# A change to a kernel

A Trainium2 kernel in Tile. Each change is traced through the code before it is run; then its result is given, and at the end why.

## The inputs

From the reference program:

~~~python
D_MODEL = 1024
BATCH = 1
SEQ = 1024
DEPTH = 1
D_MIX = D_MODEL
ATT_WIDTH = D_MIX // 2
POOL_WIDTH = D_MIX - ATT_WIDTH
HEAD_DIM = 64
N_HEADS = ATT_WIDTH // HEAD_DIM
IDX_HEADS = 4
IDX_DIM = 64
IDX_ROPE_DIM = 32
INDEX_TOPK = 256
POOL_WINDOWS = (2, 4, 8, 16)
N_POOL_GROUPS = len(POOL_WINDOWS)
POOL_CH = POOL_WIDTH // N_POOL_GROUPS
D_FF = 2816
ROPE_THETA = 10000.0
NORM_EPS = 1e-6
Q_BLOCK = 128
IN_SPLITS = (ATT_WIDTH, ATT_WIDTH, ATT_WIDTH, IDX_HEADS * IDX_DIM, IDX_DIM, IDX_HEADS, POOL_WIDTH)
IN_COLS = sum(IN_SPLITS)
kernel_name = "hybrid_dsa_multiscale_pool_macaron"
_drawn_inputs = setup_inputs
def setup_inputs(seed: int = 0) -> dict:
    key = jax.random.key(seed)
    ks = jax.random.split(key, 20)
    f32 = jnp.float32
    def nrm(k, shape, fan_in):
        return jax.random.normal(k, shape, f32) * fan_in ** -0.5
    def gain(k, shape):
        return 1.0 + 0.02 * jax.random.normal(k, shape, f32)
    L = DEPTH
    return {
        "x": jax.random.normal(ks[0], (BATCH, SEQ, D_MODEL), f32),
        "ffn1_norm": gain(ks[1], (L, D_MODEL)),
        "ffn1_w_gate": nrm(ks[2], (L, D_MODEL, D_FF), D_MODEL),
        "ffn1_w_up": nrm(ks[3], (L, D_MODEL, D_FF), D_MODEL),
        "ffn1_w_down": nrm(ks[4], (L, D_FF, D_MODEL), D_FF),
        "mix_norm": gain(ks[5], (L, D_MODEL)),
        "w_in": nrm(ks[6], (L, D_MODEL, IN_COLS), D_MODEL),
        "q_norm": gain(ks[7], (L, HEAD_DIM)),
        "k_norm": gain(ks[8], (L, HEAD_DIM)),
        "pool_w": nrm(ks[9], (L, N_POOL_GROUPS, POOL_CH, POOL_CH), POOL_CH),
        "pool_scale": 0.5 + 0.05 * jax.random.normal(ks[10], (L, POOL_WIDTH), f32),
        "w_out": nrm(ks[11], (L, D_MIX, D_MODEL), D_MIX),
        "ffn2_norm": gain(ks[12], (L, D_MODEL)),
        "ffn2_w_gate": nrm(ks[13], (L, D_MODEL, D_FF), D_MODEL),
        "ffn2_w_up": nrm(ks[14], (L, D_MODEL, D_FF), D_MODEL),
        "ffn2_w_down": nrm(ks[15], (L, D_FF, D_MODEL), D_FF),
    }
def setup_inputs(seed=0):
    import zlib
    import numpy as np
    out = dict(_drawn_inputs(seed))
    spreads = {}
    factors = {'ffn1_norm': 5.196, 'mix_norm': 5.07, 'q_norm': 8.0, 'k_norm': 8.0, 'ffn2_norm': 7.59}
    for name, (base, spread) in spreads.items():
        noise = np.random.default_rng([zlib.crc32(name.encode()), seed]).standard_normal(out[name].shape)
        drawn = base * np.exp(spread * noise) if base else spread * noise
        out[name] = __import__('jax').numpy.asarray(drawn.astype(out[name].dtype))
    for name, factor in factors.items():
        out[name] = (out[name] * factor).astype(out[name].dtype)
    return out
~~~

## The kernel

This version passes the check below. Parts that the changes do not touch are left out, as marked.

~~~python
from contextlib import ExitStack, nullcontext
import numpy as np
import concourse.bass as bass
import concourse.tile as tile
from concourse import mybir
from concourse.masks import make_identity
from concourse._compat import with_exitstack
F32 = mybir.dt.float32
F32R = mybir.dt.float32r
BF16 = mybir.dt.bfloat16
I32 = mybir.dt.int32
AF = mybir.ActivationFunctionType
ALU = mybir.AluOpType
AX = mybir.AxisListType
S = 1024
D = 1024
DFF = 2816
HALF = 512
NK = D // 128
NF = DFF // 128
NH = 8
HD = 64
NEG = -1e30
DIAG = -1e38
TOPK = 256
EPS = 1e-6
C_Q, C_K, C_V, C_I, C_U = 0, 512, 1024, 1536, 1860
N_I = 324
HIGH = 10_000_000
NPIECE = 56
@with_exitstack
def hybrid_layer(ctx: ExitStack, tc: tile.TileContext, x, ffn1_norm, ffn1_w_gate, ffn1_w_up,
# ... lines 33 to 35 left out
    sb = ctx.enter_context(tc.tile_pool(name="sb", bufs=1))
    pp = ctx.enter_context(tc.tile_pool(name="pp", bufs=1, space=bass.MemoryType.PSUM))
    dr = ctx.enter_context(tc.tile_pool(name="dr", bufs=1, space=bass.MemoryType.DRAM))
    BUFS = {"XA": 4, "XB": 4, "x8": 4, "w": 5, "qm": 2, "a": 4, "bw": 3, "R": 4, "sc": 4, "mk": 6, "t": 2,
            "st": 4, "sel": 1, "sm": 3, "st2": 1}
    PBUFS = {"fg": 3, "pv": 1, "ba": 2, "bt": 2}
    uid = [0]
    def t(tag, shape, dt=F32, role=None):
        uid[0] += 1
        return sb.tile(shape, dt, name=f"{role or tag}{uid[0]}", tag=tag, bufs=BUFS.get(tag, 1))
    def bank(tag, role=None):
        uid[0] += 1
        return pp.tile([128, 512], F32, name=f"{role or tag}{uid[0]}", tag=tag, bufs=PBUFS[tag])
    def f(ap):
        return ap.bitcast(F32)
    last_pe = [None]
    last_sp = [None]
    last_raw = [None]
    def mm(o, lhs, rhs, start, stop, goes_on=False):
        last_pe[0] = nc.tensor.matmul(o, lhs, rhs, start=start, stop=stop, skip_group_check=goes_on).ins
    def turn(o, src):
        last_pe[0] = nc.tensor.transpose(o, src, ident).ins
    def mm3(o, lh, ll, rh, rl, start, stop):
        mm(o, lh, rh, start, False)
        mm(o, lh, rl, False, False)
        mm(o, ll, rh, False, stop)
    ident = sb.tile([128, 128], F32, name="ident")
    make_identity(nc, ident)
    diag = sb.tile([128, 128], F32, name="diag")
    gains = sb.tile([128, 3, NK], F32, name="gains")
    pscale = sb.tile([128, 4], F32, name="pscale")
    gqk = sb.tile([128, 2, 2, HD], F32, name="gqk")
    ki = sb.tile([128, S], F32R, name="ki")
    wi = sb.tile([128, 8, 4], F32, name="wi")
    halo = sb.tile([128, 4, 16], F32, name="halo")
    mhalf = sb.tile([128, 8], F32, name="mhalf")
    nc.vector.memset(mhalf, -0.5)
    nc.vector.memset(halo, 0.0)
    q_dr = [dr.tile([4, 2, 128, 2, 256], F32, name=f"q_dr{h}") for h in range(2)]
    qi_dr = [[dr.tile([4, HD, 2, 128], F32, name=f"qi_dr{h}_{i}") for i in range(4)] for h in range(2)]
    k_dr = dr.tile([4, 128, 2, S], F32, name="k_dr")
    v_dr = dr.tile([S, NH, 2, HD], F32, name="v_dr")
    m_dr = [dr.tile([NK, 128, 2, HALF], F32, name=f"m_dr{h}") for h in range(2)]
    x_dr = [dr.tile([HALF, D], F32, name=f"x_dr{h}") for h in range(2)]
    a_dr = dr.tile([NF, 128, S], F32, name="a_dr")
    p_dr = [dr.tile([128, 2, 512], F32, name=f"p_dr{i}") for i in range(NPIECE)]
    xs = [None, None]
    def new_x(h):
        xs[h] = [t("x8", [128, 2, D]) for _ in range(2)]
    def x_at(h, i):
        return xs[h][i // 2][:, i % 2]
    def load_x(h, n=2):
        new_x(h)
        for i in range(0, 4, n):
            r0 = h * HALF + i * 128
            nc.sync.dma_start(xs[h][i // 2][:, i % 2:i % 2 + n],
                              x[0, r0:r0 + n * 128].rearrange("(i p) c -> p i c", p=128))
    def park_x(h):
        for i in range(2):
            nc.sync.dma_start(x_dr[h][i * 256:(i + 1) * 256].rearrange("(i p) c -> p i c", p=128), xs[h][i])
    def fetch_x(h):
        new_x(h)
        for i in range(2):
            nc.sync.dma_start(xs[h][i], x_dr[h][i * 256:(i + 1) * 256].rearrange("(i p) c -> p i c", p=128))
    def bcast(ap, n):
        return bass.AP(tensor=ap.tensor, offset=ap.offset, ap=[[0, 128], [1, n]])
    def load_gains():
        for i, g in enumerate((ffn1_norm, mix_norm, ffn2_norm)):
            nc.sync.dma_start(gains[:, i], g[0].rearrange("(k p) -> p k", p=128))
    def load_consts():
        nc.sync.dma_start(diag, c_diag)
        nc.sync.dma_start(pscale, pool_scale[0].rearrange("(g p) -> p g", p=128))
        for i, g in enumerate((q_norm, k_norm)):
            nc.sync.dma_start(gqk[:, i, 0], bcast(g, HD))
            nc.sync.dma_start(gqk[:, i, 1, :32], bcast(g[0, 32:], 32))
            nc.sync.dma_start(gqk[:, i, 1, 32:], bcast(g[0, :32], 32))
    def rstd_of(ss, n, width):
        r = t("st", [128, 8])
        nc.gpsimd.tensor_scalar(r[:, :n], ss, 1.0 / width, EPS, op0=ALU.mult, op1=ALU.add)
        nc.gpsimd.tensor_tensor(r[:, :n], r[:, :n], mhalf[:, :n], op=ALU.pow)
        return r
    def normed(h, i, tag="sc"):
        xi = t(tag, [128, D])
        junk = t("mk", [128, D], BF16)
        ss = t("st", [128, 8])
        nc.scalar.activation(junk, x_at(h, i), AF.Square, accum_out=ss[:, :1])
        r = rstd_of(ss[:, :1], 1, D)
        nc.vector.tensor_scalar(xi, x_at(h, i), r[:, :1], None, op0=ALU.mult)
        return xi
    def normed_in_place(h, i):
        xi = x_at(h, i)
        junk = t("mk", [128, D], BF16)
        ss = t("st", [128, 8])
        nc.scalar.activation(junk, xi, AF.Square, accum_out=ss[:, :1])
        r = rstd_of(ss[:, :1], 1, D)
        nc.vector.tensor_scalar(xi, xi, r[:, :1], None, op0=ALU.mult)
        return xi
    def norm_transposed(h, which, region, home="sc", tags=("ba", "bt")):
        hT = [t("X" + region, [128, 4, HALF], F32R) for j in range(4)]
        xn = []
        for i in range(4):
            xn.append(normed(h, i, home))
            yield 2.5
        for k in range(NK):
            ps = bank(tags[k % 2])
            for i in range(4):
                turn(ps[:, i * 128:(i + 1) * 128], xn[i][:, k * 128:(k + 1) * 128])
            hi, lo = hT[k // 4][:, k % 4], hT[2 + k // 4][:, k % 4]
            g = gains[:, which, k:k + 1]
            nc.scalar.activation(hi, ps, AF.Copy, scale=g)
            nc.vector.scalar_tensor_tensor(lo, ps, g, f(hi), op0=ALU.mult, op1=ALU.subtract)
            yield 0.8
        return [hT[k // 4][:, k % 4] for k in range(NK)], [hT[2 + k // 4][:, k % 4] for k in range(NK)]
    def split(hi, lo, src, eng):
        nc.scalar.copy(hi, src)
        eng.tensor_sub(lo, src, f(hi))
    def rows(ap, n0, n1, c0, c1):
        return ap[0, n0 * 128:n1 * 128, c0:c1].rearrange("(k p) c -> p k c", p=128)
    def mixer_pieces():
        for which in range(3):
            for k in range(NK):
                yield rows(w_in, k, k + 1, (C_Q, C_K, C_V)[which], (C_Q, C_K, C_V)[which] + 512)
        for k in range(NK):
            yield rows(w_in, k, k + 1, C_I, C_I + N_I)
        for g in range(4):
            for kk in range(2):
                yield rows(w_in, 4 * kk, 4 * kk + 4, C_U + g * 128, C_U + (g + 1) * 128)
        for k in range(NK):
            for c in range(2):
                yield rows(w_out, k, k + 1, c * 512, (c + 1) * 512)
    P_QKV, P_I, P_U, P_O = 0, 24, 32, 40
    pieces = enumerate(mixer_pieces())
    def make_piece():
        i, src = next(pieces, (None, None))
        if src is None:
            return
        a, b = src.shape[1:]
        raw = t("mk", [128, 512], role="praw")
        nc.sync.dma_start(raw[:, :a * b].rearrange("p (a b) -> p a b", a=a), src)
        part = [t("mk", [128, 512], F32R, "p") for _ in range(2)]
        with tc.high_priority(offset=HIGH):
            split(part[0][:, :a * b], part[1][:, :a * b], raw[:, :a * b], nc.gpsimd)
        for l in range(2):
            nc.sync.dma_start(p_dr[i][:, l, :a * b], f(part[l][:, :a * b]))
    def get_piece(i, n=512):
        w = t("bw", [128, 2, 512], F32R)
        last_sp[0] = nc.sync.dma_start(f(w[:, :, :n]), p_dr[i][:, :, :n]).ins
        return w[:, :, :n]
    def norm_blocks(which):
        small = iter(["R"] * 4 + ["bw"] * 3 + ["a"] * 4 + ["sc"])
        def operand(p):
            if p in "1267":
                x = t("XA" if p in "12" else "XB", [128, 4, HALF], F32R, "B")
                return [x[:, k] for k in range(4)]
            x = [t(next(small), [128, 2, HALF], F32R, "B") for _ in range(2)]
            return [x[k // 2][:, k % 2] for k in range(4)]
        B = {p: (operand(p), operand(p)) for p in "1267543"}
        def turned(h, k):
            ps = bank("bt" if k % 2 else "ba")
            for i in range(4):
                turn(ps[:, i * 128:(i + 1) * 128], xn[i][:, k * 128:(k + 1) * 128])
            return ps, gains[:, which, k:k + 1]
        xn = [normed_in_place(0, i) for i in range(4)]
        for k in range(NK):
            ps, g = turned(0, k)
            hi, lo = (b[k % 4] for b in B["12"[k // 4]])
            nc.scalar.activation(hi, ps, AF.Copy, scale=g)
            nc.vector.scalar_tensor_tensor(lo, ps, g, f(hi), op0=ALU.mult, op1=ALU.subtract)
        yield B
        xn = [normed_in_place(1, i) for i in range(4)]
        b22, t1 = ([t(tag, [128, 2, 512], role=role) for _ in range(2)] for tag, role in (("qm", "b22"), ("w", "t1")))
        b22, t1 = ([x[k // 2][:, k % 2] for k in range(4)] for x in (b22, t1))
        t3 = []
        for k in range(4):
            ps, g = turned(1, 4 + k)
            nc.scalar.activation(b22[k], ps, AF.Copy, scale=g)
            ps, g = turned(1, k)
            nc.vector.scalar_tensor_tensor(t1[k], ps, g, f(B["1"][0][k]), op0=ALU.mult, op1=ALU.subtract)
            t3.append(t("mk", [128, 512], role="t3"))
            nc.vector.scalar_tensor_tensor(t3[k], ps, g, b22[k], op0=ALU.mult, op1=ALU.subtract)
            nc.gpsimd.tensor_sub(t1[k], t1[k], f(B["1"][1][k]))
        for k in range(4):
            split(B["5"][0][k], B["5"][1][k], t1[k], nc.vector)
        for k in range(4):
            split(B["7"][0][k], B["7"][1][k], t3[k], nc.vector)
        yield
        for k in range(4):
            nc.gpsimd.tensor_sub(t1[k], b22[k], t1[k])
            split(B["6"][0][k], B["6"][1][k], t1[k], nc.vector)
        for k in range(4):
            split(B["3"][0][k], B["3"][1][k], b22[k], nc.vector)
        for k in range(4):
            nc.vector.tensor_sub(b22[k], f(B["2"][0][k]), t1[k])
            nc.gpsimd.tensor_add(b22[k], b22[k], f(B["2"][1][k]))
            split(B["4"][0][k], B["4"][1][k], b22[k], nc.vector)
        yield
    def first_blocks(W, tags):
        out = {}
        for p, k in (("1", 0), ("2", 4)):
            raw = t("t", [128, 4, 128], role="raw0")
            nc.sync.dma_start(raw, rows(W, k, k + 4, 0, 128))
            out[p] = t(tags[k // 4], [128, 2, 4, 128], F32R, "w0")
            with tc.high_priority(offset=HIGH):
                split(out[p][:, 0], out[p][:, 1], raw, nc.vector)
        return out
    def quad(W, j, which="1675243"):
        raw = t("x8", [128, NK, 256])
        for k in range(0, NK, 4):
# ... lines 244 to 257 left out
        return out
    def product(o, w, b, first):
        for k in range(4):
            mm(o, w[:, 0, k], b[0][k], first and k == 0, False, not first)
            mm(o, w[:, 0, k], b[1][k], False, False, not first)
            mm(o, w[:, 1, k], b[0][k], False, k == 3, not first)
# ... lines 264 to 273 left out
        home = {"1": 0, "2": 0, "6": 1, "7": 2, "4": 2, "5": 3, "3": 3}
        done = set()
        def finish(c, src):
            if gate:
                nc.scalar.activation(g[c], src, AF.Silu)
            else:
                nc.vector.scalar_tensor_tensor(g[c], src, 0.5, g[c], op0=ALU.mult, op1=ALU.mult)
                ff, col = 2 * j + int(c[0]) - 1, (int(c[1]) - 1) * HALF
                nc.sync.dma_start(a_out[ff, :, col:col + HALF], g[c])
        def c22():
            nc.vector.tensor_add(u3, u3, b[3])
            finish("22", u3)
        def add21():
            nc.vector.tensor_add(c21, u2, b[2])
            finish("21", c21)
        def add12():
            nc.vector.tensor_add(u2, u2, b[3])
            finish("12", u2)
# ... lines 292 to 311 left out
    def expand(which, wg, wu, a_out, each=None):
        state = {}
        load_x(0, 1)
        load_gains()
        early = [first_blocks(wg, ("w", "w")), first_blocks(wu, ("w", "sc"))]
        load_x(1, 1)
        stages = norm_blocks(which)
        B = next(stages)
        nxt = None
        for j in range(NF // 2):
            steps = [None, None]
            if j == 0:
                for n in range(2):
                    steps[n] = blocks(n == 0, 0, state, a_out)
                    steps[n]("1", early[n], B)
                    steps[n]("2", early[n], B)
                next(stages)
                nxt = quad(wg, 0, "57634")
                next(stages)
            for up in range(2):
                w = nxt
                step = steps[up] or blocks(not up, j, state, a_out)
                order = "57634" if j == 0 else "1675243"
                for n, p in enumerate(order):
                    if n == len(order) - 1:
                        if not up:
                            nxt = quad(wu, j, "57634" if j == 0 else "1675243")
                        elif j + 1 < NF // 2:
                            nxt = quad(wg, j + 1)
                    step(p, w, B)
            if each is not None:
                for _ in range(6):
                    each()
    GROUPS = [range(k, min(k + 4, NF)) for k in range(0, NF, 4)]
    subs = [(nc.vector,)]
    nsplit = [0]
    def split_shared(hi, lo, src):
        nsplit[0] += 1
        with tc.high_priority(offset=HIGH):
            split(hi, lo, src, subs[0][nsplit[0] % len(subs[0])])
    def down_weights(wd, gr, c):
# ... lines 353 to 360 left out
        return wts
    def down_group(h, gr, acts, wd, scale, done=None):
        n = len(gr)
        for c in range(2):
            cols = slice(c * 512, (c + 1) * 512)
            wts = down_weights(wd, gr, c)
            for i in range(4):
# ... lines 368 to 380 left out
                yield 0.68 * n
    def down(h, a_in, wd):
        for gr in GROUPS:
            n = len(gr)
            raw = t("XB", [128, 4, 512], role="rawa")
            nc.sync.dma_start(raw[:, :n], a_in[gr[0]:gr[0] + n, :, h * HALF:(h + 1) * HALF].rearrange("k p c -> p k c"))
            acts = []
            for j in range(n):
                a = t("a", [128, 2, 512], F32R)
                split_shared(a[:, 0], a[:, 1], raw[:, j])
                acts.append(a)
            yield from down_group(h, gr, acts, wd, 1.0)
    def ffn(h, hT, wg, wu, wd, done):
        hi, lo = hT
        def expand2(ff, W):
            wts = []
            for k0 in range(0, NK, 4):
                raw = t("R", [128, 4, 256], role="rawe")
                last_raw[0] = nc.sync.dma_start(raw, rows(W, k0, k0 + 4, ff * 128, (ff + 2) * 128)).ins
                wts.append(raw)
            for e in range(2):
                ps = bank("fg")
                for k0 in range(0, NK, 4):
                    w = t("w", [128, 2, 4, 128], F32R)
                    split_shared(w[:, 0], w[:, 1], wts[k0 // 4][:, :, e * 128:(e + 1) * 128])
                    for k in range(4):
                        mm3(ps, w[:, 0, k], w[:, 1, k], hi[k0 + k], lo[k0 + k], k0 + k == 0, k0 + k == NK - 1)
                yield ps
        pend = None
        for gr in GROUPS:
            acts = []
            for ff in range(gr[0], gr[-1] + 1, 2):
                s2 = []
                for pg in expand2(ff, wg):
                    s = t("t", [128, 512], role="silu")
                    with tc.high_priority(offset=HIGH):
                        nc.scalar.activation(s, pg, AF.Silu)
                    s2.append(s)
                    yield 5.4
                if pend is not None:
                    yield from down_group(*pend)
                    pend = None
                for s, pu in zip(s2, expand2(ff, wu)):
                    a = t("a", [128, 2, 512], F32R)
                    with tc.high_priority(offset=HIGH):
                        nc.vector.tensor_mul(s, s, pu)
                        nc.scalar.copy(a[:, 0], s)
                        subs[0][-1].tensor_sub(a[:, 1], s, f(a[:, 0]))
                    acts.append(a)
                    yield 5.4
            pend = (h, gr, acts, wd, 0.5, done)
        yield from down_group(*pend)
    def out_proj(h, region, last):
        mt = {}
        for k in (4, 5, 6, 7, 0, 1, 2):
            if k % 2 == 0:
                pair = t("X" + region, [128, 2, 2, HALF], F32R)
                n = 1 if k == 2 else 2
                nc.gpsimd.dma_start(pair[:, :n].rearrange("p k l c -> p k (l c)"),
                                    m_dr[h][k:k + n].rearrange("k p l c -> p k (l c)"))
            mt[k] = [pair[:, k % 2, l] for l in range(2)]
        mt[3] = last
        for c in range(2):
            banks = [bank(tag, "op") for tag in ("ba", "ba", "bt", "bt")]
            for n, k in enumerate((4, 5, 6, 7, 0, 1, 2, 3)):
                with tc.issue_after(last_raw[0]) if c == 0 and n >= 3 else nullcontext():
                    wt = get_piece(P_O + 2 * k + c)
                hi, lo = mt[k]
                for i in range(4):
                    tok = slice(i * 128, (i + 1) * 128)
                    mm3(banks[i], hi[:, tok], lo[:, tok], wt[:, 0], wt[:, 1], n == 0, n == NK - 1)
                if c == 0 and n == 5:
                    with tc.issue_after(last_sp[0]):
                        fetch_x(h)
                yield 0.0
            for i in range(4):
                xo = x_at(h, i)[:, c * 512:(c + 1) * 512]
                nc.vector.tensor_add(xo, banks[i], xo)
            yield 1.0
    def proj(hT, first, n, rounds=(("ba", "ba", "bt", "bt"),)):
        hi, lo = hT
        banks = []
        for tags in rounds:
            some = [bank(tag, "pj") for tag in tags]
            for k in range(NK):
                wt = get_piece(first + k, n)
                for i, b in enumerate(some, len(banks)):
                    tok = slice(i * 128, (i + 1) * 128)
                    mm3(b[:, :n], hi[k][:, tok], lo[k][:, tok], wt[:, 0], wt[:, 1], k == 0, k == NK - 1)
            banks += some
        return banks
    def rope_tables(h):
        cs = t("mk", [128, 4, 2, HD])
        nc.sync.dma_start(cs, c_rope[h])
        return cs
    def index_proj(h, hT, cs):
        banks = proj(hT, P_I, N_I)
        for i in range(4):
            g = 4 * h + i
            s = t("sc", [128, D])
            nc.scalar.copy(s[:, 512:512 + N_I], banks[i][:, :N_I])
            r = s[:, 512:832].rearrange("p (h d) -> p h d", d=HD)
            o = s[:, 0:320].rearrange("p (h d) -> p h d", d=HD)
            m = t("mk", [128, 512])[:, :160].rearrange("p (h d) -> p h d", d=32)
            sh = [128, 5, 2, 16]
            cv = cs[:, i, 0].rearrange("p (a b two) -> p a b two", a=2, two=2)[:, :, :, 0]
            cv = cv[:, None].to_broadcast(sh)
            ns = cs[:, i, 1].rearrange("p (a b two) -> p a b two", a=2, two=2)[:, :, :, 0]
            nc.vector.tensor_mul(o[:, :, 0:32].rearrange("p h (a b) -> p h a b", a=2),
                                 r[:, :, 0:32].rearrange("p h (a b) -> p h a b", a=2), cv)
            nc.vector.tensor_mul(m[:, :, 0:16], r[:, :, 16:32], ns[:, 0:1].to_broadcast([128, 5, 16]))
            nc.vector.tensor_mul(m[:, :, 16:32], r[:, :, 0:16], ns[:, 1:2].to_broadcast([128, 5, 16]))
            nc.vector.tensor_add(o[:, :, 0:32], o[:, :, 0:32], m)
            nc.scalar.copy(o[:, :, 32:64], r[:, :, 32:64])
            nc.scalar.copy(s[:, 320:384], s[:, 256:320])
            nc.scalar.mul(wi[:, g], s[:, 832:836], 2.0 ** -4)
            ps = bank("pv", "it")
            for j in range(3):
                turn(ps[:, j * 128:(j + 1) * 128], s[:, j * 128:(j + 1) * 128])
            q2 = t("mk", [128, 2, 2, 128], F32R)
            pq = ps[:, :256].rearrange("p (a c) -> p a c", a=2)
            nc.scalar.copy(q2[:, :, 0], pq)
            nc.vector.tensor_sub(q2[:, :, 1], pq, f(q2[:, :, 0]))
            nc.sync.dma_start(qi_dr[h][i].rearrange("(a h) d l c -> (h d) a (l c)", a=2),
                              f(q2).rearrange("p a l c -> p a (l c)"))
            k2, pk = ki[:, g * 128:(g + 1) * 128], ps[:, 256:384]
            nc.scalar.copy(k2, pk)
            nc.vector.tensor_sub(k2[64:], pk[64:], f(k2[64:]))
            yield 3.0
    def qk_proj(h, hT, cs, which):
        banks = proj(hT, P_QKV + 8 * which, 512)
        for i in range(4):
            s = t("sc", [128, D], role="qk")
            tab = t("st2", [128, 2, HD])
            nc.gpsimd.tensor_mul(tab, gqk[:, which], cs[:, i])
            n = s[:, 512:].rearrange("p (h d) -> p h d", d=HD)
            o = s[:, :512].rearrange("p (h d) -> p h d", d=HD)
            with tc.high_priority(offset=HIGH):
                nc.scalar.copy(s[:, 512:], banks[i])
            nc.scalar.activation(s[:, :512], s[:, 512:], AF.Square)
            ss = t("st", [128, 8])
            nc.vector.reduce_sum(ss, o, axis=AX.X)
            r = rstd_of(ss, 8, HD)
            nc.vector.tensor_mul(n, n, r[:, :, None].to_broadcast([128, NH, HD]))
            m = t("mk", [128, 512], role="qm").rearrange("p (h d) -> p h d", d=HD)
            nc.vector.tensor_mul(o, n, tab[:, 0:1].to_broadcast([128, NH, HD]))
            nc.gpsimd.tensor_mul(m[:, :, 0:32], n[:, :, 32:64], tab[:, 1:2, 0:32].to_broadcast([128, NH, 32]))
            nc.gpsimd.tensor_mul(m[:, :, 32:64], n[:, :, 0:32], tab[:, 1:2, 32:64].to_broadcast([128, NH, 32]))
            nc.vector.tensor_add(o, o, m)
            pt = bank("pv", "qt")
            for p in range(4):
                turn(pt[:, p * 128:(p + 1) * 128], s[:, p * 128:(p + 1) * 128])
            hi, lo = t("mk", [128, 512], F32R), t("mk", [128, 512], F32R)
            nc.scalar.copy(hi, pt)
            nc.vector.tensor_sub(lo, pt, f(hi))
            for l, v in enumerate((hi, lo)):
                if which:
                    dst = k_dr[:, :, l, h * HALF + i * 128:h * HALF + (i + 1) * 128]
                else:
                    dst = q_dr[h][:, i // 2, :, l, i % 2 * 128:(i % 2 + 1) * 128]
                nc.sync.dma_start(dst.rearrange("a p c -> p a c"), f(v).rearrange("p (a c) -> p a c", a=4))
            yield 0.0
    def v_proj(h, hT):
        banks = proj(hT, P_QKV + 16, 512)
        for i in range(4):
            hi, lo = t("mk", [128, 512], F32R), t("mk", [128, 512], F32R)
            nc.scalar.copy(hi, banks[i])
            nc.vector.tensor_sub(lo, banks[i], f(hi))
            for l, v in enumerate((hi, lo)):
                nc.sync.dma_start(v_dr[h * HALF + i * 128:h * HALF + (i + 1) * 128, :, l], f(v).rearrange("p (h d) -> p h d", d=HD))
            yield 0.0
    def pool_mixer(h, hT):
        hi, lo = hT
        tiles = []
        for g in range(4):
            ps = bank("bt", "pu")
            for kk in range(2):
                wt = get_piece(P_U + 2 * g + kk).rearrange("p l (a b) -> p l a b", a=4)
                for k in range(4):
                    mm3(ps, wt[:, 0, k], wt[:, 1, k], hi[4 * kk + k], lo[4 * kk + k],
                        kk == 0 and k == 0, kk == 1 and k == 3)
            pwt = t("mk", [128, 144])
            pw, count = pwt[:, :128], pwt[:, 128:]
            nc.sync.dma_start(pw, pool_w[0, g])
            nc.sync.dma_start(count, bcast(c_count[0, g * 16:], 16))
            po = bank("pv", "po")
            ut = t("sc", [128, D])
            nc.scalar.copy(ut[:, 16:528], ps)
            nc.scalar.copy(ut[:, 0:16], halo[:, g])
            nc.scalar.copy(halo[:, g], ut[:, 512:528])
            win = 2 << g
            for c in range(2):
                u = ut[:, 256 * c:256 * c + 272]
                bufs = [ut[:, 528:800], t("mk", [128, 512])[:, :272]]
                cur, w, b = u, 1, 0
                while w < win:
                    nxt = bufs[b]
                    nc.gpsimd.tensor_add(nxt[:, 2 * w - 1:], cur[:, 2 * w - 1:], cur[:, w - 1:272 - w])
                    cur, w, b = nxt, 2 * w, 1 - b
                o = bufs[b]
                if h == 0 and c == 0:
                    nc.vector.tensor_mul(cur[:, 16:32], cur[:, 16:32], count)
                    nc.vector.scalar_tensor_tensor(o[:, 32:], cur[:, 32:], 1.0 / win, u[:, 32:],
                                                   op0=ALU.mult, op1=ALU.subtract)
                    nc.vector.tensor_sub(o[:, 16:32], cur[:, 16:32], u[:, 16:32])
                else:
                    nc.vector.scalar_tensor_tensor(o[:, 16:], cur[:, 16:], 1.0 / win, u[:, 16:],
                                                   op0=ALU.mult, op1=ALU.subtract)
                mm(po[:, 256 * c:256 * c + 256], pw, o[:, 16:], True, True)
            m = t("sc", [128, 2, 512], F32R)
            nc.scalar.activation(m[:, 0], po, AF.Copy, scale=pscale[:, g:g + 1])
            nc.vector.scalar_tensor_tensor(m[:, 1], po, pscale[:, g:g + 1], f(m[:, 0]),
                                           op0=ALU.mult, op1=ALU.subtract)
            nc.sync.dma_start(m_dr[h][4 + g], f(m))
            yield 0.0
    def scores(h, i, sc):
        g = 4 * h + i
        n2 = (g // 2 + 1) * 256
        qi = t("qm", [128, 4, 256], F32R)
        for l in range(2):
            nc.gpsimd.dma_start(qi[l * 64:(l + 1) * 64], qi_dr[h][i].rearrange("h d l c -> d h (l c)"))
        for c0 in range(0, n2, 512):
            cw = min(512, n2 - c0)
            o = sc[:, c0:c0 + cw]
            for hd in range(4):
                b = bank("ba")
                for l in range(2):
                    mm(b[:, :cw], qi[:, hd, l * 128:(l + 1) * 128], ki[:, c0:c0 + cw], l == 0, l == 1)
                w = wi[:, g, hd:hd + 1]
                if hd == 0:
                    nc.vector.tensor_scalar(o, b[:, :cw], 0.0, w, op0=ALU.max, op1=ALU.mult)
                else:
                    r = t("mk", [128, 512])
                    nc.scalar.activation(r[:, :cw], b[:, :cw], AF.Relu)
                    nc.vector.scalar_tensor_tensor(o, r[:, :cw], w, o, op0=ALU.mult, op1=ALU.add)
                yield 0.55
        d = sc[:, g * 128:(g + 1) * 128]
        nc.vector.scalar_tensor_tensor(d, diag, DIAG, d, op0=ALU.mult, op1=ALU.add)
    def top_masks(h, tiles, sc, masks):
        m = len(tiles)
        ns = [(4 * h + i + 1) * 128 for i in tiles]
        d = m // 2
        dve, act = slice(0, d), slice(d, m)
        st = t("sel", [128, 8, 4], I32)
        c, cx, taken = (st[:, i, :m] for i in range(3))
        cnt, th, t1, mag, goal = (f(st[:, i, :m]) for i in range(3, 8))
        def count(j, op, thr):
            nc.vector.tensor_scalar(masks[j][:, :ns[j]], sc[j][:, :ns[j]], thr, None, op0=op, op1=ALU.add,
                                    accum_out=cnt[:, j:j + 1])
        def counted(op, thr):
            for j in range(m):
                count(j, op, thr[:, j:j + 1])
        for j in range(m):
            count(j, ALU.is_ge, 0.0)
            nc.vector.memset(goal[:, j:j + 1], float(TOPK) if j < d else float(2 * TOPK - ns[j]))
        nc.vector.tensor_scalar(taken, cnt, float(TOPK), None, op0=ALU.is_ge)
        nc.vector.memset(c[:, dve], -1)
        nc.vector.memset(cx[:, dve], 0)
        nc.vector.memset(c[:, act], 0x7FFFFFFF)
        nc.vector.memset(cx[:, act], -0x80000000)
        nc.vector.copy_predicated(c, taken, cx)
        nc.vector.tensor_scalar(c, c, 1 << 30, None, op0=ALU.bitwise_xor)
        for bit in range(30, -1, -1):
            for j in range(d, m):
                nc.scalar.activation(masks[j][:, :ns[j]], sc[j][:, :ns[j]], AF.Sign, bias=f(c[:, j:j + 1]),
                                     accum_out=cnt[:, j:j + 1])
            if bit:
                nc.vector.tensor_scalar(cx, c, 1 << (bit - 1), None, op0=ALU.bitwise_xor)
            for j in range(d):
                count(j, ALU.is_ge, f(c[:, j:j + 1]))
            nc.vector.tensor_tensor(taken, cnt, goal, op=ALU.is_lt)
            nc.vector.scalar_tensor_tensor(c, taken, bit, cx if bit else c, op0=ALU.logical_shift_left,
                                           op1=ALU.bitwise_xor)
            yield 0.0
        nc.vector.tensor_scalar(th[:, act], f(c[:, act]), -1.0, None, op0=ALU.mult)
        nc.vector.tensor_copy(th[:, dve], f(c[:, dve]))
        nc.vector.tensor_scalar(t1, th, -1.0, None, op0=ALU.mult)
        nc.vector.tensor_max(mag, th, t1)
        nc.vector.scalar_tensor_tensor(t1, mag, 0.625 * 2.0 ** -23, th, op0=ALU.mult, op1=ALU.add)
        counted(ALU.is_ge, t1)
        nc.vector.tensor_scalar(taken, cnt, float(TOPK), None, op0=ALU.is_ge)
        nc.vector.copy_predicated(th, taken, t1)
        nc.vector.scalar_tensor_tensor(th, mag, 2.0 ** -126, th, op0=ALU.is_ge, op1=ALU.mult)
        counted(ALU.is_gt, th)
        nc.vector.tensor_scalar(cnt, cnt, -2.0, 2.0 * TOPK, op0=ALU.mult, op1=ALU.add)
        for j in range(m):
            n, n2 = ns[j], (ns[j] + 255) // 256 * 256
            e, k, s = t("mk", [128, S], BF16)[:, :n], masks[j][:, :n], sc[j][:, :n]
            nc.vector.tensor_scalar(e, s, th[:, j:j + 1], None, op0=ALU.is_equal)
            nc.vector.tensor_tensor_scan(s, e, e, 0.0, op0=ALU.add, op1=ALU.add)
            nc.vector.scalar_tensor_tensor(e, s, cnt[:, j:j + 1], e, op0=ALU.is_le, op1=ALU.mult)
            nc.vector.tensor_add(k, k, e)
            nc.vector.tensor_scalar(k, k, 0.0, NEG, op0=ALU.is_equal, op1=ALU.mult)
            if n2 > n:
                nc.gpsimd.memset(masks[j][:, n:n2], NEG)
            yield 0.0
    def causal_mask(i, m):
        if i:
            nc.gpsimd.memset(m[:, :128], 0.0)
        else:
            nc.gpsimd.memset(m[:, 128:256], NEG)
        nc.vector.tensor_scalar(m[:, i * 128:(i + 1) * 128], diag, NEG, None, op0=ALU.mult)
    def attention(h, masks, region):
        n_k = (h + 1) * HALF
        def load_kv(hp):
# ... lines 686 to 693 left out
        def load_q(hp, ql):
            qt = t("qm", [128, 2, 512], F32R)
            src = q_dr[h][hp, ql].rearrange("(a d) l c -> d a (l c)", a=2)
            for l in range(2):
                nc.gpsimd.dma_start(qt[l * 64:(l + 1) * 64], src)
            return qt.rearrange("p a (l c) -> p a l c", l=2)
# ... lines 700 to 722 left out
        slot = [0]
# ... lines 724 to 746 left out
        for hp in range(4):
            ks, vt = load_kv(hp)
            mo = t("mk", [128, HALF], role="o")
            for ql in range(2):
                nk = 512 * h + 256 * ql + 256
                qt = load_q(hp, ql)
                for hd in range(2):
# ... lines 754 to 757 left out
                    last = ql == 1 and hd == 1
                    def pend(hd=hd, ql=ql, nk=nk, sm=sm, vt=vt, mo=mo, hp=hp, last=last):
                        values(hd, ql, nk, sm, vt, mo)
                        if last:
                            parts = [t("mk", [128, HALF], F32R, "mo") for _ in range(2)]
                            split(parts[0], parts[1], mo, nc.gpsimd)
                            if hp == 3:
                                return parts
                            for l in range(2):
                                nc.sync.dma_start(m_dr[h][hp, :, l], f(parts[l]))
        last = pend()
        yield 14.0 if h else 4.0
        return last
    def both(a, b, ratio, want):
        due = 0.0
        for _ in a:
            yield want
            due += ratio
            while due >= 1.0:
                due -= 1.0
                w = next(b, None)
                if w is not None:
                    yield w
        yield from b
    def chain(*parts):
        for p in parts:
            yield from p
    strict = [False]
    LAG = 2
    def fill(main, other):
        due, marks = 0.0, []
        while True:
            try:
                due += next(main)
            except StopIteration as e:
                return e.value
            marks.append(last_pe[0])
            mark = marks[max(0, len(marks) - 1 - LAG)]
            while due > 0.0:
                with tc.issue_after(mark) if strict[0] else nullcontext():
                    got = next(other, None)
                due = 0.0 if got is None else due - got
    def rest(other):
        for _ in other:
            pass
    def mixer(h, region):
        hT = yield from norm_transposed(h, 1, region)
        park_x(h)
        cs = rope_tables(h)
        yield from index_proj(h, hT, cs)
        masks = t("x8", [128, 4, S], BF16)
        masks = [masks[:, i] for i in range(4)]
        todo = [i for i in range(4) if 4 * h + i >= 2]
        sc = {}
        for n, i in enumerate(todo):
            if h and n < 2:
                sc[i] = t("sc", [128, S])
            else:
                if n % 2 == 0:
                    two = t("x8" if h else "XB", [128, 2, S])
                sc[i] = two[:, n % 2]
        for i in todo:
            yield from scores(h, i, sc[i])
        for i in range(4):
            if i not in todo:
                causal_mask(i, masks[i])
        yield from both(chain(pool_mixer(h, hT), qk_proj(h, hT, cs, 1), qk_proj(h, hT, cs, 0), v_proj(h, hT)),
                        top_masks(h, todo, [sc[i] for i in todo], [masks[i] for i in todo]), *((2.2, 10.0) if h else (3.5, 3.0)))
        strict[0] = True
        last = yield from attention(h, masks, region)
        yield from out_proj(h, region, last)
    expand(0, ffn1_w_gate, ffn1_w_up, a_dr, make_piece)
    load_x(0)
    load_x(1)
    load_consts()
    rest(down(0, a_dr, ffn1_w_down))
    other = down(1, a_dr, ffn1_w_down)
    fill(mixer(0, "A"), other)
    hT0 = fill(norm_transposed(0, 2, "A"), other)
    strict[0] = False
    w2 = (ffn2_w_gate, ffn2_w_up, ffn2_w_down)
    rest(other)
    other = ffn(0, hT0, *w2, out)
    fill(mixer(1, "B"), other)
    hT1 = fill(norm_transposed(1, 2, "B"), other)
    rest(other)
    rest(ffn(1, hT1, *w2, out))
def _consts():
    pos = np.arange(S, dtype=np.float32)
    inv = np.float32(10000.0) ** (-np.arange(32, dtype=np.float32) / np.float32(32))
    ang = (pos[:, None] * inv[None, :].astype(np.float32)).astype(np.float32)
    c, s = np.cos(ang).astype(np.float32), np.sin(ang).astype(np.float32)
    tab = np.stack([np.concatenate([c, c], 1), np.concatenate([-s, s], 1)], 1)
    rope = np.ascontiguousarray(tab.reshape(2, 4, 128, 2, HD).transpose(0, 2, 1, 3, 4))
    diag = np.triu(np.ones((128, 128), np.float32), 1)
    cnt = np.stack([1.0 / np.minimum(np.arange(16) + 1, 2 << g) for g in range(4)]).astype(np.float32)
    return {"rope": rope, "diag": diag, "count": cnt.reshape(1, 64)}
_INS = ["x", "ffn1_norm", "ffn1_w_gate", "ffn1_w_up", "ffn1_w_down", "mix_norm", "w_in", "q_norm", "k_norm",
        "pool_w", "pool_scale", "w_out", "ffn2_norm", "ffn2_w_gate", "ffn2_w_up", "ffn2_w_down"]
_OUTS = [((1, 1024, 1024), "float32")]
def kernel(**inputs):
    import concourse.bacc as bacc
    from concourse.bass_utils import run_bass_kernel_spmd
    nc = bacc.Bacc("TRN2", target_bir_lowering=False, num_devices=1)
    arrays, args = {}, []
    given = {n: np.ascontiguousarray(inputs[n]) for n in _INS}
    given.update(_consts())
    for n, a in given.items():
        arrays[f"in_{n}_dram"] = a
        args.append(nc.dram_tensor(f"in_{n}_dram", a.shape, mybir.dt.from_np(a.dtype), kind="ExternalInput").ap())
    for i, (shape, dtype) in enumerate(_OUTS):
        args.append(nc.dram_tensor(f"out_{i}_dram", shape, mybir.dt.from_np(np.dtype(dtype)),
                                   kind="ExternalOutput").ap())
    with tile.TileContext(nc, schedule_with_timeline_sim=True) as tc:
        hybrid_layer(tc, *args)
    r = run_bass_kernel_spmd(nc, [arrays], core_ids=[0])
    return r.results[0]["out_0_dram"]
~~~

## The check

Each version is built for the chip and then run in the instruction-level simulator with its race detector on. The run must end, and the outputs must be finite and agree with the reference within bounds. A version can fail by a data race, a semaphore race, a deadlock, NaN or inf, wrong values, a read of memory that it has not written, or a refusal by the build. The simulator fills memory that was never written with NaN and refuses most reads of bytes that still belong to an earlier tile. Tile gives a tile its slot at its first write; tiles of one tag take their slots in the order in which the code first writes them, while other ready work may be reordered; a deadlock over slots is found when the kernel is built.

## Change 1, to the kernel above

~~~diff
--- before.py
+++ after.py
@@ -122,6 +122,8 @@
         r = rstd_of(ss[:, :1], 1, D)
         nc.vector.tensor_scalar(xi, x_at(h, i), r[:, :1], None, op0=ALU.mult)
         return xi
+    def wanted(own, want):
+        return want
     def normed_in_place(h, i):
         xi = x_at(h, i)
         junk = t("mk", [128, D], BF16)
@@ -130,12 +132,12 @@
         r = rstd_of(ss[:, :1], 1, D)
         nc.vector.tensor_scalar(xi, xi, r[:, :1], None, op0=ALU.mult)
         return xi
-    def norm_transposed(h, which, region, home="sc", tags=("ba", "bt")):
+    def norm_transposed(h, which, region, home="sc", tags=("ba", "bt"), says=wanted):
         hT = [t("X" + region, [128, 4, HALF], F32R) for j in range(4)]
         xn = []
         for i in range(4):
             xn.append(normed(h, i, home))
-            yield 2.5
+            yield says(0.0, 2.5)
         for k in range(NK):
             ps = bank(tags[k % 2])
             for i in range(4):
@@ -144,7 +146,7 @@
             g = gains[:, which, k:k + 1]
             nc.scalar.activation(hi, ps, AF.Copy, scale=g)
             nc.vector.scalar_tensor_tensor(lo, ps, g, f(hi), op0=ALU.mult, op1=ALU.subtract)
-            yield 0.8
+            yield says(0.45, 0.8)
         return [hT[k // 4][:, k % 4] for k in range(NK)], [hT[2 + k // 4][:, k % 4] for k in range(NK)]
     def split(hi, lo, src, eng):
         nc.scalar.copy(hi, src)
@@ -457,27 +459,25 @@
                 xo = x_at(h, i)[:, c * 512:(c + 1) * 512]
                 nc.vector.tensor_add(xo, banks[i], xo)
             yield 1.0
-    def proj(hT, first, n, rounds=(("ba", "ba", "bt", "bt"),)):
+    def proj(hT, first, n, says, want, tags=("ba", "ba", "bt", "bt")):
         hi, lo = hT
-        banks = []
-        for tags in rounds:
-            some = [bank(tag, "pj") for tag in tags]
-            for k in range(NK):
-                wt = get_piece(first + k, n)
-                for i, b in enumerate(some, len(banks)):
-                    tok = slice(i * 128, (i + 1) * 128)
-                    mm3(b[:, :n], hi[k][:, tok], lo[k][:, tok], wt[:, 0], wt[:, 1], k == 0, k == NK - 1)
-            banks += some
+        banks = [bank(tag, "pj") for tag in tags]
+        for k in range(NK):
+            wt = get_piece(first + k, n)
+            for i, b in enumerate(banks):
+                tok = slice(i * 128, (i + 1) * 128)
+                mm3(b[:, :n], hi[k][:, tok], lo[k][:, tok], wt[:, 0], wt[:, 1], k == 0, k == NK - 1)
+            yield says(12 * n * 0.00045, want)
         return banks
     def rope_tables(h):
         cs = t("mk", [128, 4, 2, HD])
         nc.sync.dma_start(cs, c_rope[h])
         return cs
-    def index_proj(h, hT, cs):
-        banks = proj(hT, P_I, N_I)
+    def index_proj(h, hT, cs, says, home, tags):
+        banks = yield from proj(hT, P_I, N_I, says, 0.0, tags)
         for i in range(4):
             g = 4 * h + i
-            s = t("sc", [128, D])
+            s = t(home, [128, D], role="ix")
             nc.scalar.copy(s[:, 512:512 + N_I], banks[i][:, :N_I])
             r = s[:, 512:832].rearrange("p (h d) -> p h d", d=HD)
             o = s[:, 0:320].rearrange("p (h d) -> p h d", d=HD)
@@ -506,11 +506,11 @@
             k2, pk = ki[:, g * 128:(g + 1) * 128], ps[:, 256:384]
             nc.scalar.copy(k2, pk)
             nc.vector.tensor_sub(k2[64:], pk[64:], f(k2[64:]))
-            yield 3.0
-    def qk_proj(h, hT, cs, which):
-        banks = proj(hT, P_QKV + 8 * which, 512)
+            yield says(0.4, 3.0)
+    def qk_proj(h, hT, cs, which, says, want, home, tags):
+        banks = yield from proj(hT, P_QKV + 8 * which, 512, says, want, tags)
         for i in range(4):
-            s = t("sc", [128, D], role="qk")
+            s = t(home, [128, D], role="qk")
             tab = t("st2", [128, 2, HD])
             nc.gpsimd.tensor_mul(tab, gqk[:, which], cs[:, i])
             n = s[:, 512:].rearrange("p (h d) -> p h d", d=HD)
@@ -539,21 +539,21 @@
                 else:
                     dst = q_dr[h][:, i // 2, :, l, i % 2 * 128:(i % 2 + 1) * 128]
                 nc.sync.dma_start(dst.rearrange("a p c -> p a c"), f(v).rearrange("p (a c) -> p a c", a=4))
-            yield 0.0
-    def v_proj(h, hT):
-        banks = proj(hT, P_QKV + 16, 512)
+            yield says(0.45, want)
+    def v_proj(h, hT, says, want, tags):
+        banks = yield from proj(hT, P_QKV + 16, 512, says, want, tags)
         for i in range(4):
             hi, lo = t("mk", [128, 512], F32R), t("mk", [128, 512], F32R)
             nc.scalar.copy(hi, banks[i])
             nc.vector.tensor_sub(lo, banks[i], f(hi))
             for l, v in enumerate((hi, lo)):
                 nc.sync.dma_start(v_dr[h * HALF + i * 128:h * HALF + (i + 1) * 128, :, l], f(v).rearrange("p (h d) -> p h d", d=HD))
-            yield 0.0
-    def pool_mixer(h, hT):
+            yield says(0.0, want)
+    def pool_mixer(h, hT, says, want, home, tag):
         hi, lo = hT
         tiles = []
         for g in range(4):
-            ps = bank("bt", "pu")
+            ps = bank(tag, "pu")
             for kk in range(2):
                 wt = get_piece(P_U + 2 * g + kk).rearrange("p l (a b) -> p l a b", a=4)
                 for k in range(4):
@@ -564,7 +564,7 @@
             nc.sync.dma_start(pw, pool_w[0, g])
             nc.sync.dma_start(count, bcast(c_count[0, g * 16:], 16))
             po = bank("pv", "po")
-            ut = t("sc", [128, D])
+            ut = t(home, [128, D], role="ut")
             nc.scalar.copy(ut[:, 16:528], ps)
             nc.scalar.copy(ut[:, 0:16], halo[:, g])
             nc.scalar.copy(halo[:, g], ut[:, 512:528])
@@ -587,12 +587,12 @@
                     nc.vector.scalar_tensor_tensor(o[:, 16:], cur[:, 16:], 1.0 / win, u[:, 16:],
                                                    op0=ALU.mult, op1=ALU.subtract)
                 mm(po[:, 256 * c:256 * c + 256], pw, o[:, 16:], True, True)
-            m = t("sc", [128, 2, 512], F32R)
+            m = t(home, [128, 2, 512], F32R, "pm")
             nc.scalar.activation(m[:, 0], po, AF.Copy, scale=pscale[:, g:g + 1])
             nc.vector.scalar_tensor_tensor(m[:, 1], po, pscale[:, g:g + 1], f(m[:, 0]),
                                            op0=ALU.mult, op1=ALU.subtract)
             nc.sync.dma_start(m_dr[h][4 + g], f(m))
-            yield 0.0
+            yield says(6.5, want)
     def scores(h, i, sc):
         g = 4 * h + i
         n2 = (g // 2 + 1) * 256
@@ -800,47 +800,77 @@
     def rest(other):
         for _ in other:
             pass
-    def mixer(h, region):
-        hT = yield from norm_transposed(h, 1, region)
-        park_x(h)
-        cs = rope_tables(h)
-        yield from index_proj(h, hT, cs)
-        masks = t("x8", [128, 4, S], BF16)
-        masks = [masks[:, i] for i in range(4)]
-        todo = [i for i in range(4) if 4 * h + i >= 2]
-        sc = {}
-        for n, i in enumerate(todo):
-            if h and n < 2:
-                sc[i] = t("sc", [128, S])
-            else:
-                if n % 2 == 0:
-                    two = t("x8" if h else "XB", [128, 2, S])
-                sc[i] = two[:, n % 2]
+    MINE = ("ba", "ba", "bt", "bt")
+    BESIDE = ("fg", "fg", "fg", "bt")
+    def projections(h, hT, cs, says, want, homes, tags):
+        yield from pool_mixer(h, hT, says, want, homes[0], tags[3])
+        yield from qk_proj(h, hT, cs, 1, says, want, homes[1], tags)
+        yield from qk_proj(h, hT, cs, 0, says, want, homes[1], tags)
+        yield from v_proj(h, hT, says, want, tags)
+    def new_masks():
+        masks = t("x8", [128, 4, S], BF16, "masks")
+        return [masks[:, i] for i in range(4)]
+    def search(h, masks, todo, sc):
+        return top_masks(h, todo, [sc[i] for i in todo], [masks[i] for i in todo])
+    def first_mixer():
+        hT = yield from norm_transposed(0, 1, "A")
+        park_x(0)
+        cs = rope_tables(0)
+        yield from index_proj(0, hT, cs, wanted, "sc", MINE)
+        masks = new_masks()
+        two = t("XB", [128, 2, S])
+        sc = {2: two[:, 0], 3: two[:, 1]}
+        for i in (2, 3):
+            yield from scores(0, i, sc[i])
+        for i in range(2):
+            causal_mask(i, masks[i])
+        yield from both(projections(0, hT, cs, wanted, 0.0, ("sc", "sc"), MINE), search(0, masks, [2, 3], sc),
+                        1.3, 2.5)
+        strict[0] = True
+        last = yield from attention(0, masks, "A")
+        yield from out_proj(0, "A", last)
+    filling = [True]
+    def either(own, want):
+        return own if filling[0] else want
+    beside = {}
+    def second_mixer_opens():
+        hT = yield from norm_transposed(1, 1, "B", "a", ("fg", "fg"), either)
+        park_x(1)
+        cs = rope_tables(1)
+        yield from index_proj(1, hT, cs, either, "a", BESIDE)
+        yield from projections(1, hT, cs, either, 2.7, ("w", "R"), BESIDE)
+        beside["done"] = True
+    def second_mixer():
+        masks = new_masks()
+        todo = list(range(4))
+        sc = {0: t("sc", [128, S]), 1: t("sc", [128, S])}
+        two = t("x8", [128, 2, S])
+        sc.update({2: two[:, 0], 3: two[:, 1]})
         for i in todo:
-            yield from scores(h, i, sc[i])
-        for i in range(4):
-            if i not in todo:
-                causal_mask(i, masks[i])
-        yield from both(chain(pool_mixer(h, hT), qk_proj(h, hT, cs, 1), qk_proj(h, hT, cs, 0), v_proj(h, hT)),
-                        top_masks(h, todo, [sc[i] for i in todo], [masks[i] for i in todo]), *((2.2, 10.0) if h else (3.5, 3.0)))
+            yield from scores(1, i, sc[i])
+        for _ in search(1, masks, todo, sc):
+            yield 3.4
         strict[0] = True
-        last = yield from attention(h, masks, region)
-        yield from out_proj(h, region, last)
+        last = yield from attention(1, masks, "B")
+        yield from out_proj(1, "B", last)
     expand(0, ffn1_w_gate, ffn1_w_up, a_dr, make_piece)
     load_x(0)
     load_x(1)
     load_consts()
     rest(down(0, a_dr, ffn1_w_down))
-    other = down(1, a_dr, ffn1_w_down)
-    fill(mixer(0, "A"), other)
+    opening = second_mixer_opens()
+    other = chain(down(1, a_dr, ffn1_w_down), opening)
+    fill(first_mixer(), other)
     hT0 = fill(norm_transposed(0, 2, "A"), other)
     strict[0] = False
     w2 = (ffn2_w_gate, ffn2_w_up, ffn2_w_down)
-    rest(other)
-    other = ffn(0, hT0, *w2, out)
-    fill(mixer(1, "B"), other)
-    hT1 = fill(norm_transposed(1, 2, "B"), other)
-    rest(other)
+    filling[0] = False
+    step2 = ffn(0, hT0, *w2, out)
+    fill(other, step2)
+    fill(second_mixer(), step2)
+    hT1 = fill(norm_transposed(1, 2, "B"), step2)
+    strict[0] = False
+    rest(step2)
     rest(ffn(1, hT1, *w2, out))
 def _consts():
     pos = np.arange(S, dtype=np.float32)
~~~

### Trace

1. The hunks in order.
- `wanted` is added, and `norm_transposed` yields `says(...)`.
- `proj` becomes a generator that yields after each k. It holds four PSUM banks named by `tags` across those yields and takes one `bw` tile per k.
- `index_proj`, `qk_proj`, `v_proj` and `pool_mixer` take `home`, `tags`, `says` and `want`.
- `mixer` splits into `first_mixer`, `second_mixer_opens` and `second_mixer`. The opening's tiles use tags `a`, `w` and `R`, and its projections use banks `("fg", "fg", "fg", "bt")`.
- The driver makes `other = chain(down(1, ...), opening)` and fills `first_mixer` with it. Later `fill(other, step2)` finishes any remainder of the opening.

2. Sizes of the new homes. `a` is [128,2,512] fp32, `w` is [128,2,4,128] and `R` is [128,4,256], each 4 KiB per partition. `[128, D]` fp32 is also 4 KiB, so no tag grows. The engines of the operations are unchanged, and no GpSimd operand moves to PSUM.

3. Slots of `x8` (4). After `load_x` both halves fill four. `park_x(0)` frees two, and `masks` takes one. `fetch_x(0)` in `out_proj` needs two: the spare one and the masks' slot after attention. In `second_mixer`, xs[0] holds two, and masks and `two` take the two freed by `park_x(1)`. That fits. `park_x(1)` follows `down(1)` in the chain, so it stores finished rows, and `norm_transposed` reads `xs[1]` before `fetch_x(1)` replaces it.

4. Could region XB collide? The first mixer's score tile `two` is XB, and its last reader is in `top_masks`. `down(1)` also uses XB as `rawa`. The opening's four hT tiles come after both in the chain, or wait on the search, which reads nothing from the opening. No cycle shows here.

5. DRAM and constants. `ki` columns 512 to 1023 and `wi[:, 4:8]` are written by the opening while attention 0 runs. Scores of half 0 have n2 = 512 and read `ki[:, 0:512]`, so nothing is overwritten. `halo` is written by half 0's pool before the opening's pool is emitted, so its order stands. Tile tracks the accesses to `k_dr` and `v_dr`.

6. How far does `other` get before `out_proj(0)`? `down(1)` yields 0.68·n eight times per group, over 22 rows of k: 8 × 0.68 × 22 ≈ 120.
The main stream's printed budget is: norm 4 × 2.5 + 8 × 0.8 = 16.4; index 4 × 3.0 = 12; scores 2 × 4 × 0.55 = 4.4; `both` with pool 4, qk 12 + 12 and v 12 yields = 40 × 2.5 = 100. That is about 133 before attention, so the opening has started by then with about 13 spent.
The budget yields inside attention are partly left out. The printed one is `yield 14.0 if h else 4.0`, after the last `pend()`. There are 4 × 2 × 2 = 16 steps over hp, ql and hd. If that is the per-step yield, attention adds about 64, which is an inference.

7. Opening costs while `filling[0]` is True: norm 8 × 0.45 = 3.6; index projection 8 × 12 × 324 × 0.00045 ≈ 14, plus 1.6; pool 4 × 6.5 = 26, cumulative about 45. K projection is 8 × 12 × 512 × 0.00045 ≈ 22.1 plus 4 × 0.45, cumulative about 69. Q projection then runs to about 91 before its evacuation.
With about 197 − 120 = 77 spent at the start of `out_proj(0)`, the opening is suspended inside the Q projection, near k = 3. Most budgets between about 45 and 115 also land inside some `proj`, because evacuation costs little or nothing.

8. What is held at that suspension? `banks = [bank(tag, "pj") for tag in tags]` are all four written at k = 0, so the opening owns three `fg` and one of the two `bt` slots. They are released only after k = 7 and the copies `nc.scalar.copy(s[:, 512:], banks[i])`.

9. `out_proj` takes `("ba", "ba", "bt", "bt")`. At n = 0 it writes banks[0] and [1] in `ba` and banks[2] in the remaining `bt`. banks[3] needs a second `bt`, which the opening holds. Can the opening be advanced in between? `out_proj` says `yield 0.0` for all eight n, and `fill` calls the other stream only `while due > 0.0`. On leaving attention due is at most 0, so all eight steps of c = 0 are emitted before another opening step.

10. Could reordering let the opening's later matmuls go first? Each needs `wt = get_piece(first + k, n)`, a `bw` tile, and `BUFS["bw"]` is 3. Tag order is code order, so `out_proj`'s eight `bw` tiles precede the opening's next one.
- wt0 is read by `mm3(banks[i], ...)` for i = 0..3, and the i = 3 reads need banks[3], so wt0 is never released.
- wt1 and wt2 take the other two slots and stay likewise.
- wt3 waits for wt0, and the opening's next piece stands behind wt7.

The cycle is: banks[3] waits for the opening's `bt`; that waits for the opening's k = 7; that waits for a `bw` slot behind wt0..wt7; those wait for banks[3]. Priority cannot break it.

11. Does the old code have this? `proj` there had no yield, so its `bt` and `bw` tiles were never suspended halfway. The new yields create the partial hold.

12. Overlap at the end of `both`. Half 0's `v_proj` holds both `bt` from about budget 103 to 133, and the opening's index projection asks for one at about 124. By then v's k loop is about done, and evacuation needs only `mk`. The margin is thin, but no certain cycle shows.

13. The tail beside ffn(0). By the same budget some of `v_proj` may remain under `fill(other, step2)`. ffn's `fg` tiles would wait for v's banks. v's progress needs `bw` and `mk`, which the printed ffn code does not take, so this closes. For `mk`, the printed tiles that are needed at once are cs, up to two of the opening's, `mo` and `last`'s two, 6 of 6. Attention's hidden tiles are not counted.

14. Weighing. No uninitialised read, race or illegal operand shows. The leading fault is the circular wait over `bt` and `bw` when `out_proj(0)` begins with a suspended projection. It rests on attention's budget, partly left out, but a wide range of values lands inside a `proj`. The forecast is a slot deadlock, found when the kernel is built.

Verdict before the run: it deadlocks (chance of passing: 17 in 100).

### Result

The version deadlocked.

~~~text
DeadlockException: Deadlock detected!
Tile st21405_8460 (needed by I-8461, InstTensorTensor from kernel.py::515) is waiting for a slot of tag 'st2' of pool 'sb' (bufs=1); all of that tag's slots are held by st21397_8433.
Tile qm1598_9498 (needed by I-9499, InstDMACopy from kernel.py::601) is waiting for a slot of tag 'qm' of pool 'sb' (bufs=2); all of that tag's slots are held by qm1558_9330, qm1581_9422.
Tile bw1358_8164 (needed by I-8165, InstDMACopy from kernel.py::184) is waiting for a slot of tag 'bw' of pool 'sb' (bufs=3); all of that tag's slots are held by bw1355_8122, bw1356_8136, bw1357_8150.
Tile op1354_8121 (needed by I-8133, InstMatmult from kernel.py::55) is waiting for a slot of tag 'bt' of pool 'pp' (bufs=2); all of that tag's slots are held by op1353_8120, pj1313_7903.
If the tiles on a line above must be live at the same time, raise bufs= for their tag or give some of them another tag.
  line 901, in kernel: with tile.TileContext(nc, schedule_with_timeline_sim=True) as tc:
~~~

## Trying a fix

Steps 8 to 10 found it: `pj1313` is the opening's bank beside `op1353` in `bt`; `op1354` is banks[3]; `bw1355`, `bw1356` and `bw1357` are the first three weights. `out_proj` needs a bank no suspended projection holds: `pv`, which the opening never keeps across a yield.

~~~diff
--- before.py
+++ after.py
@@ -444,5 +444,5 @@
         mt[3] = last
         for c in range(2):
-            banks = [bank(tag, "op") for tag in ("ba", "ba", "bt", "bt")]
+            banks = [bank(tag, "op") for tag in ("ba", "ba", "bt", "pv")]
             for n, k in enumerate((4, 5, 6, 7, 0, 1, 2, 3)):
                 with tc.issue_after(last_raw[0]) if c == 0 and n >= 3 else nullcontext():
~~~

Only one `bt` is now wanted beside the opening's, so all four banks can start and the `bw` tiles drain. The eight steps yield 0.0, so no `pv` user comes between them. PSUM keeps 8 banks. Risks are attention's left-out use of `pv`, which likely ends before, and a hidden second cycle: the rest of the projections beside ffn(0) share `fg` and `R`. Recounted, that order closes, so passing is likelier than not. Chance of passing: 75 in 100.

The patched version passed the check.

The run confirms that one bank tag cures the deadlock and that nothing behind it fails the check; the patched version was not run on a chip. It does not prove the forecast's readings of left-out lines, attention's last `pv` use among them. The patch cures the fault and keeps the interleaving. It gives up `out_proj`'s second `bt` bank for the only `pv` slot, in half 1 too. Finishing the suspended projection before `out_proj` takes its banks is another place to mend, and it was not tried.

## Why change 1 failed

The rule comes from the section on the check and from the message: tiles of a tag get slots at first write in code order, and a wait cycle over slots stops the build.

`out_proj` asked for the same banks in the passing kernel. There `proj` had no yield, so no projection was left half emitted, and the printed `down` and `ffn` lines take no `bw`.

On a chip. The build stops while the instructions are being ordered, so no program exists and nothing reaches a chip.

The trace in hindsight. Steps 8 to 10 decided it, and the cycle they give holds. That the suspended projection's next piece stands behind `out_proj`'s follows from code order, not from the message.

Step 1 is loose: `v_proj` takes no `home`, `index_proj` no `want`, and `pool_mixer` a single `tag`; nothing rests on it. Recounted: 8 × 0.68 × 22 = 119.7; 16.4 + 12 + 4.4 + 100 = 132.8; the K projection ends near 69 and Q's loop near 91.

Steps 6 and 7 rested on attention's budget, partly left out, and step 13 left its hidden tiles uncounted. The first result settles the main doubt: the suspension did fall inside a projection. The held `st2` tile points to `qk_proj`; the message does not say whether K or Q. The patched version passed with the tail beside ffn(0) unchanged, which fits step 13.

To carry over. When a generator gains yields between first writing PSUM banks and its last matmul, check whether code emitted during the pause needs more slots of those tags than remain, and meanwhile holds, or stands ahead in code order for, the slots the paused generator needs to finish. The two together close the cycle: in the patched version `out_proj` still takes the remaining `bt` slot and still queues ahead on `bw`, and it passes.
